# A change to a kernel

A Trainium2 kernel in raw Bass. Each change is traced through the code before it is run; then its result is given, and at the end why.

## The inputs

From the reference program:

~~~python
D_MODEL = 1024
BATCH = 1
SEQ = 256
DEPTH = 2
GRID_W = 64
CTX_LEN = 256
N_MIXERS = 2
N_SSD = (DEPTH + 1) // 2
N_ATT = DEPTH // 2
RMS_EPS = 1e-6
SSD_EXPAND = 2
SSD_INNER = SSD_EXPAND * D_MODEL
SSD_HEADDIM = 64
SSD_HEADS = SSD_INNER // SSD_HEADDIM
SSD_GROUPS = 4
SSD_STATE = 128
SSD_CONV = 5
SSD_CHUNK = 128
SSD_CONV_DIM = SSD_INNER + 2 * SSD_GROUPS * SSD_STATE
SSD_IN_DIM = SSD_INNER + SSD_CONV_DIM + 2 * SSD_HEADS
DA_HEADS = D_MODEL // 128
DA_HEAD_DIM = 64
DA_V_DIM = 2 * DA_HEAD_DIM
DA_IN_DIM = DA_HEADS * (4 * DA_HEAD_DIM + DA_V_DIM)
Q_BLOCK = 128
ROPE_BASE = 10000.0
N_EXPERTS = 16
N_GROUPS = 4
EXPERTS_PER_GROUP = N_EXPERTS // N_GROUPS
TOP_K = 2
D_EXPERT = D_MODEL // 2
kernel_name = "hybrid_ssd_diffattn_grouped_moe_dit"
F32 = jnp.float32
~~~

The reference program's inputs, by name, type and shape:

~~~text
x: float32 [1, 256, 1024]
c: float32 [1, 1024]
ctx: float32 [1, 256, 1024]
c_ctx: float32 [1024]
ada_w: float32 [2, 1024, 6144]
ada_b: float32 [2, 6144]
norm1_g: float32 [2, 1024]
norm2_g: float32 [2, 1024]
ssd_w_in: float32 [1, 1024, 5184]
ssd_conv_w: float32 [1, 5, 3072]
ssd_conv_b: float32 [1, 3072]
ssd_dt_bias: float32 [1, 2, 32]
ssd_a_log: float32 [1, 2, 32]
ssd_d: float32 [1, 32]
ssd_norm_g: float32 [1, 2048]
ssd_w_out: float32 [1, 2048, 1024]
da_w_in: float32 [1, 1024, 3072]
da_q_norm: float32 [1, 2, 64]
da_k_norm: float32 [1, 2, 64]
da_lam_q: float32 [1, 2, 64]
da_lam_k: float32 [1, 2, 64]
da_sub_norm: float32 [1, 128]
da_w_out: float32 [1, 1024, 1024]
router_w: float32 [1024, 16]
router_b: float32 [16]
moe_w_gate: float32 [2, 16, 1024, 512]
moe_w_up: float32 [2, 16, 1024, 512]
moe_w_down: float32 [2, 16, 512, 1024]
~~~

## The kernel

This version passes the check below. Parts that the changes do not touch are left out, as marked.

~~~python
import math
from contextlib import ExitStack
import numpy as np
import concourse.bass as bass
from concourse import mybir
F32 = mybir.dt.float32
I32 = mybir.dt.int32
U32 = mybir.dt.uint32
ALU = mybir.AluOpType
ACT = mybir.ActivationFunctionType
AX = mybir.AxisListType
P = 128
D = 1024
KD = D // P
TT = 4
T = TT * P
NB = 512
# ... lines 18 to 20 left out
INNER = 2048
# ... lines 22 to 31 left out
DA_H = 8
# ... lines 33 to 35 left out
NE = 16
NG = 4
EPG = NE // NG
DE = D // 2
CAP = P
BIG = 1.0e30
class Chain:
    def __init__(self, eng, sem):
        self.eng, self.sem, self.at, self.k = eng, sem, 0, 0
# ... lines 45 to 51 left out
        self.at, self.k, self.per = i * per + self.start, 0, per
# ... lines 53 to 55 left out
        self.at, self.k = 0, self.start + n * self.per
def rope_tables():
    t = np.arange(SEG)
    pos = np.stack([t // 64, t % 64], -1).astype(np.float32)
# ... lines 60 to 66 left out
def backbone(nc, x, c, ctx, c_ctx, ada_w, ada_b, norm1_g, norm2_g,
# ... lines 68 to 71 left out
    with es:
        def sb(name, shape, dt=F32):
            return es.enter_context(nc.sbuf_tensor(name, shape, dt))
        def sem(name):
            return es.enter_context(nc.semaphore(name))
        ring = sb("ring", [P, SLOTS, SLOT])
        X = sb("X", [P, TT, D])
        hT = sb("hT", [P, KD, T])
        ARENA = 18432
        arena = sb("arena", [P, ARENA])
        ident = sb("ident", [P, P])
        tri_up = sb("tri_up", [P, P])
# ... lines 84 to 87 left out
        psum = es.enter_context(nc.psum_tensor("psum", [P, 8, NB], F32))
# ... lines 89 to 92 left out
        def carve(base, at, *shape):
            n = int(np.prod(shape))
            v = base[:, at:at + n]
            if len(shape) == 2:
                v = v.rearrange("p (a b) -> p a b", a=shape[0])
            if len(shape) == 3:
                v = v.rearrange("p (a b c) -> p a b c", a=shape[0], b=shape[1])
            return v
# ... lines 101 to 147 left out
        dve_step = sem("dve_step")
# ... lines 149 to 230 left out
        class Norm:
# ... lines 232 to 243 left out
            def load(self, eng, wait):
                eng.dma_start(self.gb, row(self.g)).then_inc(self.s["par_in"], 16)
                wait(eng)
                for cd in self.conds:
                    eng.dma_start(self.A[:, cd - self.conds[0], :], mod_row(self.layer, self.vs + 1, cd)).then_inc(self.s["par_in"], 16)
# ... lines 249 to 265 stand in the diff
                    act.wait_ge(*self.src_ready[n])
                act.activation(self.junk, self.src[:, t, :], ACT.Square, accum_out=ss[:, t:t + 1]).then_inc(self.s["sumsq"], 1)
                act.wait_ge(self.s["sumsq"], self.at["sumsq"] + n + 1)
            def transposed_out(self, act, n):
                t = self.tiles[n]
                if self.store:
                    act.wait_ge(self.s["h_ready"], self.at["h_ready"] + n + 1)
                    act.dma_start(self.h_d[n * P:(n + 1) * P, :], self.h[:, n % 2, :]).then_inc(self.stored[n % 2], 16)
                act.wait_ge(self.s["h_T"], self.at["h_T"] + n + 1)
                for hf in range(2):
                    act.activation(hT[:, 4 * hf:4 * hf + 4, t * P:(t + 1) * P],
                                   psum[:, 2 * (n % 2) + hf, :].rearrange("p (k t) -> p k t", k=4),
                                   ACT.Copy).then_inc(self.s["evac"], 1)
# ... lines 279 to 292 left out
            def tile(self, v, step, n):
# ... lines 294 to 309 left out
                else:
# ... lines 311 to 317 stand in the diff
                    pe.wait_ge(self.s["h_ready"], self.at["h_ready"] + n + 1)
                    if n >= 2:
                        pe.wait_ge(self.s["evac"], self.at["evac"] + 2 * (n - 1))
                    for k in range(KD):
                        m = pe.transpose(psum[:, 2 * (n % 2) + k // 4, (k % 4) * P:(k % 4 + 1) * P],
                                         self.h[:, n % 2, k * P:(k + 1) * P], ident[:, :])
                    m.then_inc(self.s["h_T"], 1)
        norm_a = Norm("norm_a", xa, 0, norm1_g[0], 0, range(TT), (0, 1), (Abc, Sbc, gbc, hbuf, junk), None)
        NT = INNER // P
        BCN = 8
# ... lines 328 to 353 left out
        S = carve(Xflat, 2816, 3, 2 * P)
# ... lines 355 to 408 left out
        wo_mm = sem("wo_mm")
# ... lines 410 to 412 left out
        def over(v, n):
            return v.rearrange("p (h o) -> p h o", o=1).broadcast_to([P, v.shape[1], n])
# ... lines 415 to 853 left out
        def wout_part(pe, n, k0, k1):
            t, half = WO[n]
            for k in range(k0, k1):
                pe.wait_ge(yT_ready, k + 1)
                mm = pe.matmul(psum[:, wout_bank(n), :], yT[:, k, t * P:(t + 1) * P], slot((4 + k // KD, k // KD)[half], KD)[:, k % KD, :],
                               start=(k == 0), stop=(k == NT - 1))
            return mm
# ... lines 861 to 865 left out
        def wout_tensor(pe):
# ... lines 867 to 871 left out
            for n in range(1, 2 * TT):
                if n == 2:
                    for kk in range(2):
# ... lines 875 to 892 stand in the diff
            moe0.norm.prepare(v, step)
# ... lines 894 to 896 left out
            for n, (t, half) in enumerate(WO):
# ... lines 898 to 902 left out
                                            op0=ALU.mult, op1=ALU.mult))
# ... lines 904 to 909 stand in the diff
# ... lines 910 to 925 left out
# ... lines 926 to 934 stand in the diff
                self.conds = (0, 1) if nt == 4 else (1,)
                self.groups = order
                G = self.ng = len(order)
                assert sorted(r for g in order for r in g) == list(range(NE))
# ... lines 939 to 950 stand in the diff
                phases += [(G - 1, 2)]
# ... lines 952 to 961 left out
# ... lines 962 to 970 stand in the diff
# ... lines 971 to 976 left out
# ... lines 977 to 983 stand in the diff
                self.y_rows = self.y_d[0:self.main, :].rearrange("(p g) d -> g p d", g=G)
                self.norm = Norm(f"{tag}_norm", X, layer, norm2_g[layer], 3, self.tiles, self.conds, norm_bufs, norm_before)
                self.norm.store, self.norm.stored, self.norm.stored_at, self.norm.h_d = True, self.row_stored, self.at["rows"], self.h_d
                self.norm.split = True
# ... lines 988 to 997 stand in the diff
                self.topi = k(nt, 8).bitcast(U32)
# ... lines 999 to 1004 left out
                self.pos = k(2, nt).bitcast(I32)
# ... lines 1006 to 1015 stand in the diff
# ... lines 1016 to 1018 left out
            def router_load(self, eng):
                eng.dma_start(self.rw, router_w.rearrange("(p k) e -> p k e", p=P)).then_inc(self.s["router_in"], 16)
                eng.dma_start(self.rb, row(router_b)).then_inc(self.s["router_in"], 16)
# ... lines 1022 to 1034 stand in the diff
                for k in range(KD):
# ... lines 1036 to 1128 stand in the diff
                step(tt(out=self.ws, in0=self.w[:, 0, :], in1=self.w[:, 1, :], op=ALU.add))
                step(v.reciprocal(self.ws, self.ws))
                for k in range(2):
# ... lines 1132 to 1148 stand in the diff
                        pool.wait_ge(self.s["h_T_mm"], self.at["h_T_mm"] + n - 1)
                    pool.indirect_dma_start(out=hg[:, n % 2, :], out_offset=None, in_=self.h_d,
                                            in_offset=bass.IndirectOffsetOnAxis(ap=self.idx[:, n:n + 1], axis=0)).then_inc(self.g_in[n % 2], 16)
            def weights(self, e, m):
                w_ = (moe_w_gate, moe_w_up, moe_w_down)[m][self.layer, bass.ds(e, 1)]
                return w_.rearrange("o (p k) n -> p (o k) n", p=P), (KD, KD, KE)[m]
            def sync_first(self, sp, waits):
                for i in range(SLOTS):
                    for w_ in waits[i]:
                        sp.wait_ge(*w_)
                    m, r = self.seq[i]
# ... lines 1160 to 1166 stand in the diff
                    if r not in expert:
# ... lines 1168 to 1183 left out
            def gate_or_up(self, pe, n, j, m):
                self.product(pe, n, m, 2 + m, hgT[:, j]).then_inc((self.s["gate_mm"], self.s["up_mm"])[m], 1)
            def u_transpose(self, pe, n, j):
                pe.wait_ge(self.s["u_ready"], self.at["u_ready"] + n + 1)
                for k in range(KE):
                    m = pe.transpose(psum[:, 4, k * P:(k + 1) * P], us[:, j, k * P:(k + 1) * P], ident[:, :])
# ... lines 1190 to 1197 stand in the diff
            def tokens_transpose(self, pe, n, j):
                pe.wait_ge(self.g_in[j], self.at["g_in"][j] + 16 * (n // 2) + 16)
                if n:
                    pe.wait_ge(self.s["hgT_a"], self.at["hgT_a"] + n)
                    pe.wait_ge(self.s["hgT_b"], self.at["hgT_b"] + n)
# ... lines 1203 to 1205 left out
            def tensor(self, pe):
                s, at, G = self.s, self.at, self.ng
                self.tokens_transpose(pe, 0, 0)
                pe.wait_ge(s["hgT_a"], at["hgT_a"] + 1)
                pe.wait_ge(s["hgT_b"], at["hgT_b"] + 1)
                self.gate_or_up(pe, 0, 0, 0)
                self.tokens_transpose(pe, 1, 1)
                self.gate_or_up(pe, 0, 0, 1)
                for n in range(G - 1):
                    j = n % 2
                    pe.wait_ge(s["hgT_a"], at["hgT_a"] + n + 2)
                    pe.wait_ge(s["hgT_b"], at["hgT_b"] + n + 2)
                    pe.wait_ge(s["silu"], at["silu"] + n + 1)
                    self.gate_or_up(pe, n + 1, 1 - j, 0)
                    self.u_transpose(pe, n, j)
                    if n + 2 < G:
                        self.tokens_transpose(pe, n + 2, j)
                    self.gate_or_up(pe, n + 1, 1 - j, 1)
                    self.down(pe, n, j)
                self.u_transpose(pe, G - 1, (G - 1) % 2)
                self.down(pe, G - 1, (G - 1) % 2)
# ... lines 1227 to 1232 left out
            def scalar(self, act):
                s, at = self.s, self.at
                def tokens(n):
                    dst, src = self.copy_tokens(act, n, n % 2, 0)
                    act.activation(dst, src, ACT.Copy).then_inc(s["hgT_a"], 1)
                def silu(n):
                    act.wait_ge(s["gate_mm"], at["gate_mm"] + n + 1)
                    act.activation(u[:, n % 2, :], psum[:, 2, :], ACT.Silu).then_inc(s["silu"], 1)
                def rows_out(n):
                    j = n % 2
# ... lines 1243 to 1250 stand in the diff
                tokens(1)
                for n in range(self.ng):
                    if n + 1 < self.ng:
                        silu(n + 1)
                    if n + 2 < self.ng:
                        tokens(n + 2)
                    rows_out(n)
            def vector(self, v):
# ... lines 1259 to 1261 left out
                    v.tensor_copy(dst, src).then_inc(s["hgT_b"], 1)
# ... lines 1263 to 1271 left out
                for n in range(self.ng):
                    j = n % 2
                    v.wait_ge(s["uT_mm"], at["uT_mm"] + n + 1)
                    v.tensor_copy(uT[:, j, :, :], psum[:, 4, :].rearrange("p (k c) -> p k c", k=KE)).then_inc(s["uT_ready"], 1)
# ... lines 1276 to 1279 left out
                    v.wait_ge(s["down_mm"], at["down_mm"] + n + 1)
# ... lines 1281 to 1287 stand in the diff
                    with eng.Fori(0, self.nt) as r:
# ... lines 1289 to 1297 left out
            def pool_more(self, pool):
                o = self.o
                def body(e, r, n):
                    pool.wait_ge(o["pe"], 4 * n + 1)
                    pool.dma_start(self.idx[:, 0:1], self.tok_d[self.main:self.rows, :].rearrange("(r p e) o -> r e p o", e=NE, p=P)[bass.ds(r, 1), bass.ds(e, 1)]
                                   .rearrange("a b p o -> (a b p) o"), allow_slow_non_contiguous=True).then_inc(o["idx"], 16)
                    pool.wait_ge(o["idx"], 16 * n + 16)
                    pool.sem_inc(o["turn"], 1)
# ... lines 1306 to 1311 stand in the diff
                    self.combine_pool(pool, self.y_d)
                with pool.Else():
                    self.combine_pool(pool, self.y_d[0:self.main, :])
            def tensor_more(self, pe):
                o = self.o
                def body(e, r, n):
# ... lines 1318 to 1332 left out
                    for half in range(2):
                        for k in range(KE):
                            m = pe.matmul(psum[:, 5 + half, :], uT[:, 0, k, :], slot(self.slots[2], KE)[:, k, half * NB:(half + 1) * NB],
# ... lines 1336 to 1343 stand in the diff
                o = self.o
# ... lines 1345 to 1373 left out
            def combine_pool(self, pool, table):
                s, at = self.s, self.at
                for j in range(2):
                    pool.wait_ge(self.row_stored[j], self.end["rows"][j])
                for m, n in enumerate(self.back_order):
                    if m >= 2:
                        pool.wait_ge(s["combined"], at["combined"] + m - 1)
                    for k in range(2):
# ... lines 1382 to 1388 stand in the diff
                s, at = self.s, self.at
# ... lines 1390 to 1398 left out
                v.tensor_tensor(out=X[:, t, :], in0=X[:, t, :], in1=c0, op=ALU.add).then_inc(s["combined"], 1)
        most = sb("most", [P, 1], I32)
# ... lines 1401 to 1407 stand in the diff
        v_tok = carve(arena, 6144, TT, D)
# ... lines 1409 to 1425 left out
        pk = carver(hflat, 0)
        pr = [pk(2, T) for _ in range(2)]
        attT = [pk(TT, P) for _ in range(2)]
        o_tok = carve(arena, 0, LT, D)
# ... lines 1430 to 1436 stand in the diff
                                "exp_done mixed p_T p_copied o_mm o_copied o_sq o_rms o_normed oT_mm oT_copied out_mm out_added gate_in").split()})
# ... lines 1438 to 1472 left out
        def att_tensor(pe):
# ... lines 1474 to 1544 left out
            for t in range(LT):
                for n in range(2):
# ... lines 1547 to 1549 left out
                    for k in range(KD):
# ... lines 1551 to 1556 stand in the diff
            for m_, (n, t) in enumerate(QKV):
# ... lines 1558 to 1667 left out
        moe1 = Moe("moe1", 1, range(2, TT),
                   ((0, 1), (2,), (4, 5), (6, 7), (8, 9), (10, 11), (3,), (12, 13), (14, 15)),
                   qkv_slot[2:6] + out_slot, [f + 1 + (s_ in out_slot) for s_, f in enumerate(qkv_fill)], moe0, norm_b,
                   (carve(arena, 10240, 1, D), carve(arena, 11264, 1, D), carve(arena, 12288, D), carve(arena, 13312, 3, D), carve(arena, 6144, D)))
        moe1.norm.src_ready = [(A["out_added"], 2 * n + 2) for n in range(LT)]
# ... lines 1673 to 1725 left out
        def _(act):
# ... lines 1727 to 1736 left out
            norm_a.scalar(act, lambda e: e.wait_ge(x_in, 32))
# ... lines 1738 to 1751 stand in the diff
        def _(v):
            step = Chain(v, dve_step)
            setup_vector(v, step)
# ... lines 1755 to 1761 stand in the diff
            for m in range(TT):
                moe0.combine_vector(v, step, m)
                if m:
# ... lines 1765 to 1771 stand in the diff
                moe1.combine_vector(v, step, m)
        @block.tensor
        def _(pe):
# ... lines 1775 to 1805 left out
~~~

## The check

Each version is built for the chip and then run in the instruction-level simulator with its race detector on. The run must end, and the outputs must be finite and agree with the reference within bounds. A version can fail by a data race, a semaphore race, a deadlock, NaN or inf, wrong values, a read of memory that it has not written, or a refusal by the build. The simulator fills memory that was never written with NaN and refuses most reads of bytes that still belong to an earlier tile. The race detector takes semaphore waits and drains, with what follows from them, as order. Queue order serves between TensorE's matmuls and transposes, except in the row-tile case below; on another engine it does not order a compute instruction's write after an earlier compute instruction's read, whatever the distance. It also counts as data races, when nothing orders them, two engines on one PSUM bank and 32-partition quadrant, reads included; two matmuls from different row tiles of one tiling mode into one bank and quadrant; and two Pool instructions in which different Q7 cores both read or both write the same 16 partitions, the cores being counted from each operand's start partition. A wait on an engine's compute instruction covers its earlier compute instructions. Most reads of SBUF or PSUM bytes last written under another tensor's name are refused, padding included.

## Change 1, to the kernel above

~~~diff
--- before.py
+++ after.py
@@ -249,17 +249,11 @@
                     eng.dma_start(self.S[:, cd - self.conds[0], :], mod_row(self.layer, self.vs, cd)).then_inc(self.s["par_in"], 16)
             def scalar(self, act, wait):
                 wait(act)
-                N_ = len(self.tiles)
-                for n in range(N_):
-                    self.square(act, n)
-                    if self.early:
-                        for m in {0: (), 1: (0, 1)}.get(n, (n,)):
-                            self.transposed_out(act, m)
-                    elif n >= 2:
+                for n in range(len(self.tiles) + 2):
+                    if n < len(self.tiles):
+                        self.square(act, n)
+                    if n >= 2:
                         self.transposed_out(act, n - 2)
-                if not self.early:
-                    for n in range(max(N_ - 2, 0), N_):
-                        self.transposed_out(act, n)
             def square(self, act, n):
                 t = self.tiles[n]
                 if self.src_ready:
@@ -311,7 +305,6 @@
                     v.tensor_tensor(out=h, in0=h, in1=shift, op=ALU.add).then_inc(self.s["h_ready"], 1)
             split = False
             store = False
-            early = False
             src_ready = None
             def tensor(self, pe, part=None):
                 for n in part or range(len(self.tiles)):
@@ -875,18 +868,19 @@
                         wait_full(pe, kk, 1)
                 if n >= 3:
                     pe.wait_ge(wo_added, n - 1)
-                wout_part(pe, n, 0, NT).then_inc(wo_mm, 1)
+                wout_part(pe, n, 0, KD)
+                if n == 7:
+                    moe0.logits_part(pe, 1)
+                wout_part(pe, n, KD, NT).then_inc(wo_mm, 1)
                 if n == 4:
                     moe0.norm.tensor(pe, (0, 1))
                     pe.wait_ge(moe0.s["router_in"], 48)
                 if n == 5:
-                    moe0.logits(pe, 0)
-                    moe0.logits(pe, 1)
+                    moe0.logits_part(pe, 0)
                 if n == 6:
                     moe0.norm.tensor(pe, (2,))
-            moe0.logits(pe, 2)
             moe0.norm.tensor(pe, (3,))
-            moe0.logits(pe, 3).then_inc(moe0.s["logits_mm"], 1)
+            moe0.logits_part(pe, 2)
         def wout_vector(v, step):
             v.wait_ge(rs_mm, 1)
             v.tensor_scalar(ss[:, 0:TT], psum[:, 3, 0:TT], 1.0 / INNER, EPS, ALU.mult, ALU.add).then_inc(y_ms, 1)
@@ -904,6 +898,10 @@
                 v.tensor_tensor(out=X[:, t, part], in0=X[:, t, part], in1=tmp, op=ALU.add).then_inc(wo_added, 1)
                 if half:
                     moe0.norm.tile(v, step, t)
+                if n == 6:
+                    moe0.route_vector(v, step, 0)
+            for p in (1, 2):
+                moe0.route_vector(v, step, p)
         hg = carve(arena, 8192, 2, D)
         hgT = carve(arena, 10240, 2, KD, P)
         u = carve(arena, 12288, 2, DE)
@@ -926,9 +924,10 @@
         def expand(v, n):
             return v.rearrange("p a (b o) -> p a b o", o=1).broadcast_to([P, v.shape[1], v.shape[2], n])
         NPRE = 2
+        M_READY, AB_READY, IDX_READY, PERM_READY, POS_READY = range(1, 6)
         class Moe:
             def __init__(self, tag, layer, tiles, order, slots, fills, before, norm_before, norm_bufs):
-                self.bank = 7 if len(tiles) == TT else 5
+                self.bank = 7 if len(tiles) == TT else 4
                 self.back_order = (2, 3, 0, 1) if len(tiles) == TT else (0, 1)
                 self.layer, self.tiles, self.nt, self.slots, self.fills = layer, list(tiles), len(tiles), slots, fills
                 nt = self.nt
@@ -939,12 +938,12 @@
                 self.main = G * P
                 self.rows = self.main + nt * P * NE
                 revkey = [NE - 1 - e + (100000 * (NPRE - e) if e < NPRE else 0) for e in range(NE)]
-                cap, base = [0] * NE, [0] * NE
+                cap, lanes, grp = [0] * NE, [0] * NE, [0] * NE
                 for g, ranks in enumerate(order):
                     for lane, r in enumerate(ranks):
-                        cap[r] = P // len(ranks)
-                        base[r] = lane * (P // len(ranks)) * G + g
-                self.tab_d = nc.inline_tensor(np.array([revkey, cap, base], np.float32), f"{tag}_tab_d").ap()
+                        cap[r], lanes[r], grp[r] = P // len(ranks), lane * (P // len(ranks)), g
+                self.tab_d = nc.inline_tensor(np.array([revkey, cap, lanes, grp], np.float32), f"{tag}_tab_d").ap()
+                self.parts = ((0, 2), (2, 3), (3, 4)) if nt == 4 else ((0, 1), (1, 2))
                 phases = [(0, 0), (0, 1)]
                 for n in range(1, G):
                     phases += [(n, 0), (n, 1), (n - 1, 2)]
@@ -962,9 +961,9 @@
                 self.last_slots = [self.place[t_[1:]][0] for t_ in self.taken[-SLOTS:]]
                 self.end_fills = loads
                 halves = [(G + 1) // 2, G // 2]
-                counts = dict(router_in=48, table_zeroed=16, logits_mm=1, pool_const=4, consts=1, perm_ready=1,
-                              rank_mm=1, pos_ready=1, scattered=32 * nt, idx_in=16, h_T_mm=G, hgT_a=G, hgT_b=G, gate_mm=G, silu=G,
-                              up_mm=G, u_ready=G, uT_mm=G, uT_ready=G, down_mm=G, ya=G + 1, yb=G + 1, gates_in=16 * len(self.conds), combined=nt)
+                counts = dict(router_in=48, table_zeroed=16, logits_mm=len(self.parts), sig=len(self.parts), pool_const=4, consts=2,
+                              route_done=5, rank_mm=2, h_T_mm=G, hgT_a=G, hgT_b=G, gate_mm=G, silu=G,
+                              up_mm=G, u_ready=G, uT_mm=G, uT_ready=G, down_mm=G, ya=G, yb=G, gates_in=16 * len(self.conds), combined=nt)
                 if before is None:
                     self.s = dict(**{n: sem(f"moe_{n}") for n in counts})
                     self.at = dict(**{n: 0 for n in counts}, rows=(0, 0), g_in=(0, 0), back_in=0)
@@ -977,7 +976,7 @@
                 self.end = dict(**{n: self.at[n] + c_ for n, c_ in counts.items()}, back_in=self.at["back_in"] + 16 * nt,
                                 rows=tuple(self.at["rows"][j] + 16 * (nt // 2 + halves[j]) for j in range(2)),
                                 g_in=tuple(self.at["g_in"][j] + 16 * halves[j] for j in range(2)))
-                self.o = dict(**{n: sem(f"{tag}_more_{n}") for n in "weights idx turn rows pe act dve stored".split()})
+                self.o = dict(**{n: sem(f"{tag}_more_{n}") for n in "weights scat idx turn rows pe act dve stored".split()})
                 self.h_d = nc.dram_tensor(f"{tag}_h_d", [P * nt, D], F32).ap()
                 self.tok_d = nc.dram_tensor(f"{tag}_tok_d", [self.rows, 1], I32).ap()
                 self.y_d = nc.dram_tensor(f"{tag}_y_d", [self.rows, D], F32).ap()
@@ -988,10 +987,13 @@
                 k = carver(arena, 16384)
                 self.rw = k(KD, NE)
                 self.rb = k(NE)
-                self.tab = k(3, NE)
+                self.tab = k(4, NE)
                 self.strict = k(P)
-                self.iota = k(NE)
-                self.sc, self.bi, self.m, self.pre, self.oh1, self.oh2, self.t16 = (k(nt, NE) for _ in range(7))
+                self.iota128 = k(P)
+                self.iota = self.iota128[:, 0:NE]
+                self.sc, self.bi, self.m, self.pre, self.t16 = (k(nt, NE) for _ in range(5))
+                self.oh12 = k(2 * nt, NE)
+                self.oh1, self.oh2 = self.oh12[:, 0:nt, :], self.oh12[:, nt:2 * nt, :]
                 self.pair = k(nt * NG, 6)
                 self.gpad = k(nt, 8)
                 self.top = k(nt, 8)
@@ -1006,10 +1008,17 @@
                 self.tok = k(nt).bitcast(I32)
                 self.idx = k(G).bitcast(I32)
                 self.zero = k(self.rows // P).bitcast(I32)
-                self.iint = k(NE).bitcast(I32)
-                self.key, self.rank, self.cap, self.base, self.permf = (k(NE) for _ in range(5))
+                self.iint = k(P).bitcast(I32)
+                self.key, self.rank, self.base, self.permf = (k(NE) for _ in range(4))
+                self.cle = k(3, NE)
+                self.cap, self.lane, self.grp = (self.cle[:, n, :] for n in range(3))
                 self.perm = k(NE).bitcast(I32)
-                self.grid, self.hit = k(NE, NE), k(NE, NE)
+                self.slotv, self.grpv, self.tokf = k(2 * nt), k(2 * nt), k(nt)
+                self.onehot_g = k(2 * nt, G)
+                self.onehot_s = carve(arena, 10240, 2 * nt, P)
+                self.grid, self.hit = carve(arena, 11264, NE, NE), carve(arena, 11520, NE, NE)
+                self.grid3 = carve(arena, 11776, 3, NE, NE)
+                self.prod = carve(arena, 11264, 2 * nt, NE)
             def fill(self, m, r):
                 return self.place[(m, r)]
             def used(self, i):
@@ -1022,13 +1031,14 @@
                 eng.dma_start(self.tab.rearrange("p a e -> p (a e)"), row(self.tab_d.rearrange("a e -> (a e)"))).then_inc(self.s["router_in"], 16)
             def router_pool_start(self, pool, step):
                 nt = self.nt
-                pool.iota(self.iint, pattern=[[1, NE]], base=0, channel_multiplier=0).then_inc(self.s["pool_const"], 1)
+                pool.iota(self.iint, pattern=[[1, P]], base=0, channel_multiplier=0).then_inc(self.s["pool_const"], 1)
                 pool.iota(self.tok, pattern=[[P, nt]], base=0, channel_multiplier=1).then_inc(self.s["pool_const"], 1)
                 pool.memset(self.zero, 0).then_inc(self.s["pool_const"], 1)
                 pool.memset(self.gpad, -BIG).then_inc(self.s["pool_const"], 1)
                 pool.wait_ge(self.s["pool_const"], self.at["pool_const"] + 4)
                 pool.dma_start(self.tok_d.rearrange("(p n) o -> p (n o)", p=P), self.zero).then_inc(self.s["table_zeroed"], 16)
-                pool.tensor_copy(self.iota, self.iint).then_inc(self.s["consts"], 1)
+                pool.tensor_copy(self.iota128, self.iint).then_inc(self.s["consts"], 1)
+                pool.tensor_copy(self.tokf, self.tok).then_inc(self.s["consts"], 1)
             def logits(self, pe, n):
                 t0 = self.tiles[0]
                 pe.wait_ge(self.norm.s["evac"], self.norm.at["evac"] + 2 * (n + 1))
@@ -1036,93 +1046,122 @@
                     m = pe.matmul(psum[:, self.bank, n * NE:(n + 1) * NE], hT[:, k, (t0 + n) * P:(t0 + n + 1) * P], self.rw[:, k, :],
                                   start=(k == 0), stop=(k == KD - 1))
                 return m
+            def logits_part(self, pe, p):
+                for n in range(*self.parts[p]):
+                    m = self.logits(pe, n)
+                m.then_inc(self.s["logits_mm"], 1)
             def router_tensor(self, pe):
                 s, at, nt = self.s, self.at, self.nt
-                if not self.norm.early:
-                    pe.wait_ge(s["router_in"], at["router_in"] + 48)
-                    for n in range(nt + 1):
-                        if n < nt:
-                            self.norm.tensor(pe, (n,))
-                        if n:
-                            m = self.logits(pe, n - 1)
-                    m.then_inc(s["logits_mm"], 1)
-                pe.wait_ge(s["yb"], at["yb"] + 1)
+                pe.wait_ge(s["route_done"], at["route_done"] + M_READY)
                 flat = "p t e -> p (t e)"
                 pe.matmul(psum[:, 6, 0:nt * NE], self.strict, self.m.rearrange(flat), start=True, stop=False)
                 pe.matmul(psum[:, 6, 0:nt * NE], ones[:, :], self.pre.rearrange(flat), start=False, stop=True)
                 pe.matmul(psum[:, 6, 128:128 + NE], ones[:, :], self.t16[:, 0, :], start=True, stop=True).then_inc(s["rank_mm"], 1)
-            def router_scalar(self, act):
-                s, at, nt = self.s, self.at, self.nt
-                act.wait_ge(s["logits_mm"], at["logits_mm"] + 1)
-                act.activation(self.sc.rearrange("p t e -> p (t e)"), psum[:, self.bank, 0:nt * NE], ACT.Sigmoid).then_inc(s["ya"], 1)
-            def router_vector(self, v, step):
+                pe.wait_ge(s["route_done"], at["route_done"] + AB_READY)
+                for n in range(2 * nt):
+                    m = pe.matmul(psum[:, 6, 256:256 + self.ng], self.onehot_s[:, n, :], self.onehot_g[:, n, :],
+                                  start=(n == 0), stop=(n == 2 * nt - 1))
+                m.then_inc(s["rank_mm"], 1)
+            def sigmoid_part(self, act, p):
+                n0, n1 = self.parts[p]
+                act.wait_ge(self.s["logits_mm"], self.at["logits_mm"] + p + 1)
+                act.activation(self.sc[:, n0:n1, :].rearrange("p t e -> p (t e)"), psum[:, self.bank, n0 * NE:n1 * NE],
+                               ACT.Sigmoid).then_inc(self.s["sig"], 1)
+            def many(self, x_, n):
+                return x_.rearrange("p (o e) -> p o e", o=1).broadcast_to([P, n, x_.shape[1]])
+            def route_vector(self, v, step, p):
                 s, at, nt = self.s, self.at, self.nt
                 tt = v.tensor_tensor
-                def many(x_):
-                    return x_.rearrange("p (o e) -> p o e", o=1).broadcast_to([P, nt, x_.shape[1]])
-                v.wait_ge(s["consts"], at["consts"] + 1)
-                v.wait_ge(s["router_in"], at["router_in"] + 48)
-                v.wait_ge(s["ya"], at["ya"] + 1)
-                step(tt(out=self.bi, in0=self.sc, in1=many(self.rb), op=ALU.add))
-                b = self.bi.rearrange("p t (g e) -> p (t g) e", g=NG)
-                step(tt(out=self.pair[:, :, 0:2], in0=b[:, :, 0:4:2], in1=b[:, :, 1:4:2], op=ALU.add))
-                step(tt(out=self.pair[:, :, 2:4], in0=b[:, :, 0:2], in1=b[:, :, 2:4], op=ALU.add))
-                step(tt(out=self.pair[:, :, 4:5], in0=b[:, :, 0:1], in1=b[:, :, 3:4], op=ALU.add))
-                step(tt(out=self.pair[:, :, 5:6], in0=b[:, :, 1:2], in1=b[:, :, 2:3], op=ALU.add))
-                step(v.tensor_reduce(out=self.gpad[:, :, 0:NG], in_=self.pair.rearrange("p (t g) s -> p t g s", g=NG), axis=AX.X, op=ALU.max))
-                for n in range(nt):
+                n0, n1 = self.parts[p]
+                nn, tl = n1 - n0, slice(n0, n1)
+                if p == 0:
+                    v.wait_ge(s["consts"], at["consts"] + 2)
+                    v.wait_ge(s["router_in"], at["router_in"] + 48)
+                    step(tt(out=self.strict, in0=tri_up[:, :], in1=ident[:, :], op=ALU.subtract))
+                    step(v.memset(self.pre[:, 0, :], 0.0))
+                v.wait_ge(s["sig"], at["sig"] + p + 1)
+                bi = self.bi[:, tl, :]
+                step(tt(out=bi, in0=self.sc[:, tl, :], in1=self.many(self.rb, nn), op=ALU.add))
+                b = bi.rearrange("p t (g e) -> p (t g) e", g=NG)
+                pair = self.pair[:, NG * n0:NG * n1, :]
+                step(tt(out=pair[:, :, 0:2], in0=b[:, :, 0:4:2], in1=b[:, :, 1:4:2], op=ALU.add))
+                step(tt(out=pair[:, :, 2:4], in0=b[:, :, 0:2], in1=b[:, :, 2:4], op=ALU.add))
+                step(tt(out=pair[:, :, 4:5], in0=b[:, :, 0:1], in1=b[:, :, 3:4], op=ALU.add))
+                step(tt(out=pair[:, :, 5:6], in0=b[:, :, 1:2], in1=b[:, :, 2:3], op=ALU.add))
+                step(v.tensor_reduce(out=self.gpad[:, tl, 0:NG], in_=pair.rearrange("p (t g) s -> p t g s", g=NG), axis=AX.X, op=ALU.max))
+                for n in range(n0, n1):
                     step(v.max(self.top[:, n, :], self.gpad[:, n, :]))
                     step(v.max_index(self.topi[:, n, :], self.top[:, n, :], self.gpad[:, n, :]))
-                step(v.tensor_copy(self.gi, self.topi[:, :, 0:1]))
-                step(tt(out=self.gmask, in0=many(self.iota[:, 0:NG]), in1=self.gi.broadcast_to([P, nt, NG]), op=ALU.is_equal))
-                g4 = expand(self.gmask, EPG)
+                step(v.tensor_copy(self.gi[:, tl, :], self.topi[:, tl, 0:1]))
+                gm = self.gmask[:, tl, :]
+                step(tt(out=gm, in0=self.many(self.iota[:, 0:NG], nn), in1=self.gi[:, tl, :].broadcast_to([P, nn, NG]), op=ALU.is_equal))
+                step(v.tensor_scalar(gm, gm, -1.0, BIG, ALU.add, ALU.mult))
                 split = "p t (g e) -> p t g e"
-                step(tt(out=self.bi.rearrange(split, g=NG), in0=self.bi.rearrange(split, g=NG), in1=g4, op=ALU.mult))
-                step(v.tensor_scalar(self.gmask, self.gmask, -1.0, BIG, ALU.add, ALU.mult))
-                step(tt(out=self.bi.rearrange(split, g=NG), in0=self.bi.rearrange(split, g=NG), in1=g4, op=ALU.add))
-                for n in range(nt):
+                step(tt(out=bi.rearrange(split, g=NG), in0=bi.rearrange(split, g=NG), in1=expand(gm, EPG), op=ALU.add))
+                for n in range(n0, n1):
                     step(v.max(self.top[:, n, :], self.bi[:, n, :]))
                     step(v.max_index(self.topi[:, n, :], self.top[:, n, :], self.bi[:, n, :]))
-                step(v.tensor_copy(self.e1, self.topi[:, :, 0:2]))
+                step(v.tensor_copy(self.e1[:, tl, :], self.topi[:, tl, 0:2]))
                 for k, oh in enumerate((self.oh1, self.oh2)):
-                    step(tt(out=oh, in0=many(self.iota), in1=self.e1[:, :, k:k + 1].broadcast_to([P, nt, NE]), op=ALU.is_equal))
-                step(tt(out=self.m, in0=self.oh1, in1=self.oh2, op=ALU.add))
-                step(v.memset(self.pre[:, 0, :], 0.0))
-                for n in range(1, nt):
-                    step(tt(out=self.pre[:, n, :], in0=self.pre[:, n - 1, :], in1=self.m[:, n - 1, :], op=ALU.add))
-                step(tt(out=self.t16[:, 0, :], in0=self.pre[:, nt - 1, :], in1=self.m[:, nt - 1, :], op=ALU.add))
-                tt(out=self.strict, in0=tri_up[:, :], in1=ident[:, :], op=ALU.subtract).then_inc(s["yb"], 1)
+                    step(tt(out=oh[:, tl, :], in0=self.many(self.iota, nn), in1=self.e1[:, tl, k:k + 1].broadcast_to([P, nn, NE]), op=ALU.is_equal))
+                step(tt(out=self.m[:, tl, :], in0=self.oh1[:, tl, :], in1=self.oh2[:, tl, :], op=ALU.add))
+                for n in range(n0, min(n1, nt - 1)):
+                    step(tt(out=self.pre[:, n + 1, :], in0=self.pre[:, n, :], in1=self.m[:, n, :], op=ALU.add))
+                if n1 == nt:
+                    tt(out=self.t16[:, 0, :], in0=self.pre[:, nt - 1, :], in1=self.m[:, nt - 1, :], op=ALU.add).then_inc(s["route_done"], 1)
+            def place_vector(self, v, step):
+                s, at, nt, G = self.s, self.at, self.nt, self.ng
+                tt = v.tensor_tensor
                 v.wait_ge(s["rank_mm"], at["rank_mm"] + 1)
                 counts = psum[:, 6, 128:128 + NE]
+                place = psum[:, 6, 0:nt * NE].rearrange("p (t e) -> p t e", t=nt)
                 def outer(x_):
                     return x_.rearrange("p (e o) -> p e o", o=1).broadcast_to([P, NE, NE])
                 def inner(x_):
                     return x_.rearrange("p (o e) -> p o e", o=1).broadcast_to([P, NE, NE])
+                def over_k(x_):
+                    return x_.rearrange("p (o t) e -> p o t e", o=1).broadcast_to([P, 2, nt, NE])
                 step(v.scalar_tensor_tensor(out=self.key, in0=counts, scalar=float(NE), in1=self.tab[:, 0, :], op0=ALU.mult, op1=ALU.add))
                 step(tt(out=self.grid, in0=inner(self.key), in1=outer(self.key), op=ALU.is_gt))
                 step(v.tensor_reduce(out=self.rank, in_=self.grid, axis=AX.X, op=ALU.add))
                 step(tt(out=self.hit, in0=outer(self.rank), in1=inner(self.iota), op=ALU.is_equal))
+                hit3 = self.hit.rearrange("p (o e) r -> p o e r", o=1).broadcast_to([P, 3, NE, NE])
+                tab3 = self.tab[:, 1:4, :].rearrange("p a (o r) -> p a o r", o=1).broadcast_to([P, 3, NE, NE])
+                step(tt(out=self.grid3, in0=hit3, in1=tab3, op=ALU.mult))
+                step(v.tensor_reduce(out=self.cle, in_=self.grid3, axis=AX.X, op=ALU.add))
+                step(tt(out=self.prod, in0=self.oh12, in1=self.many(self.grp, 2 * nt), op=ALU.mult))
+                step(v.tensor_reduce(out=self.grpv, in_=self.prod, axis=AX.X, op=ALU.add))
+                ohg = self.onehot_g
+                step(tt(out=ohg, in0=self.many(self.iota[:, 0:G], 2 * nt), in1=over(self.grpv, G), op=ALU.is_equal))
+                ohg4 = ohg.rearrange("p (k t) g -> p k t g", k=2)
+                tok4 = self.tokf.rearrange("p (o t u) -> p o t u", o=1, u=1).broadcast_to([P, 2, nt, G])
+                step(tt(out=ohg4, in0=ohg4, in1=tok4, op=ALU.mult))
+                step(tt(out=self.pre, in0=place, in1=self.many(self.cap, nt), op=ALU.subtract))
+                step(tt(out=self.bi, in0=place, in1=self.many(self.lane, nt), op=ALU.add))
+                step(v.tensor_scalar(self.t16, self.pre, 0.0, 1000.0, ALU.is_ge, ALU.mult))
+                step(tt(out=self.bi, in0=self.bi, in1=self.t16, op=ALU.add))
+                step(tt(out=self.prod.rearrange("p (k t) e -> p k t e", k=2), in0=self.oh12.rearrange("p (k t) e -> p k t e", k=2), in1=over_k(self.bi), op=ALU.mult))
+                step(v.tensor_reduce(out=self.slotv, in_=self.prod, axis=AX.X, op=ALU.add))
+                tt(out=self.onehot_s, in0=self.many(self.iota128, 2 * nt), in1=over(self.slotv, P), op=ALU.is_equal).then_inc(s["route_done"], 1)
+                v.wait_ge(s["rank_mm"], at["rank_mm"] + 2)
+                v.tensor_copy(self.idx, psum[:, 6, 256:256 + G]).then_inc(s["route_done"], 1)
                 step(tt(out=self.grid, in0=self.hit, in1=outer(self.iota), op=ALU.mult))
                 step(v.tensor_reduce(out=self.permf, in_=self.grid.rearrange("p e r -> p r e"), axis=AX.X, op=ALU.add))
-                v.tensor_copy(self.perm, self.permf).then_inc(s["perm_ready"], 1)
-                for x_, out_ in ((1, self.cap), (2, self.base)):
-                    step(tt(out=self.grid, in0=self.hit, in1=inner(self.tab[:, x_, :]), op=ALU.mult))
-                    step(v.tensor_reduce(out=out_, in_=self.grid, axis=AX.X, op=ALU.add))
+                v.tensor_copy(self.perm, self.permf).then_inc(s["route_done"], 1)
+                step(v.scalar_tensor_tensor(out=self.base, in0=self.lane, scalar=float(G), in1=self.grp, op0=ALU.mult, op1=ALU.add))
                 step(tt(out=self.key, in0=counts, in1=self.cap, op=ALU.subtract))
                 step(v.tensor_reduce(out=self.gi[:, 0, :], in_=self.key, axis=AX.X, op=ALU.max))
                 step(v.tensor_scalar(self.gi[:, 0, :], self.gi[:, 0, :], 0.0, None, ALU.max))
                 step(v.tensor_copy(most[:, :], self.gi[:, 0, :]))
-                place = psum[:, 6, 0:nt * NE].rearrange("p (t e) -> p t e", t=nt)
-                step(tt(out=self.pre, in0=place, in1=many(self.cap), op=ALU.subtract))
-                step(v.scalar_tensor_tensor(out=self.bi, in0=place, scalar=float(self.ng), in1=many(self.base), op0=ALU.mult, op1=ALU.add))
-                step(v.scalar_tensor_tensor(out=self.t16, in0=self.pre, scalar=float(NE), in1=many(self.iota), op0=ALU.mult, op1=ALU.add))
+                step(v.scalar_tensor_tensor(out=self.bi, in0=place, scalar=float(self.ng), in1=self.many(self.base, nt), op0=ALU.mult, op1=ALU.add))
+                step(v.scalar_tensor_tensor(out=self.t16, in0=self.pre, scalar=float(NE), in1=self.many(self.iota, nt), op0=ALU.mult, op1=ALU.add))
                 step(v.scalar_tensor_tensor(out=self.t16, in0=self.t16, scalar=float(self.main), in1=self.bi, op0=ALU.add, op1=ALU.subtract))
                 step(v.scalar_tensor_tensor(out=self.t16, in0=self.pre, scalar=0.0, in1=self.t16, op0=ALU.is_ge, op1=ALU.mult))
                 step(tt(out=self.bi, in0=self.bi, in1=self.t16, op=ALU.add))
                 for k, oh in enumerate((self.oh1, self.oh2)):
                     step(tt(out=self.t16, in0=oh, in1=self.bi, op=ALU.mult))
                     step(v.tensor_reduce(out=self.posf[:, k, :], in_=self.t16, axis=AX.X, op=ALU.add))
-                v.tensor_copy(self.pos, self.posf).then_inc(s["pos_ready"], 1)
+                v.tensor_copy(self.pos, self.posf).then_inc(s["route_done"], 1)
                 for k, oh in enumerate((self.oh1, self.oh2)):
                     step(tt(out=self.t16, in0=oh, in1=self.sc, op=ALU.mult))
                     step(v.tensor_reduce(out=self.w[:, k, :], in_=self.t16, axis=AX.X, op=ALU.add))
@@ -1132,17 +1171,16 @@
                     step(tt(out=self.w[:, k, :], in0=self.w[:, k, :], in1=self.ws, op=ALU.mult))
             def router_pool(self, pool):
                 s, at, nt = self.s, self.at, self.nt
-                pool.wait_ge(s["table_zeroed"], at["table_zeroed"] + 16)
-                pool.wait_ge(s["pos_ready"], at["pos_ready"] + 1)
-                for k in range(2):
-                    for n in range(nt):
-                        pool.indirect_dma_start(out=self.tok_d, out_offset=bass.IndirectOffsetOnAxis(ap=self.pos[:, k, n:n + 1], axis=0),
-                                                in_=self.tok[:, n:n + 1], in_offset=None).then_inc(s["scattered"], 16)
-                pool.wait_ge(s["scattered"], at["scattered"] + 32 * nt)
-                pool.dma_start(self.idx, self.tok_d[0:self.main, :].rearrange("(p g) o -> p (g o)", g=self.ng)).then_inc(s["idx_in"], 16)
-                pool.wait_ge(s["idx_in"], at["idx_in"] + 16)
                 for j in range(2):
                     pool.wait_ge(self.row_stored[j], self.at["rows"][j] + 16 * (nt // 2))
+                pool.wait_ge(s["route_done"], at["route_done"] + IDX_READY)
+            def scatter_tokens(self, pool):
+                pool.wait_ge(self.s["table_zeroed"], self.at["table_zeroed"] + 16)
+                for k in range(2):
+                    for n in range(self.nt):
+                        pool.indirect_dma_start(out=self.tok_d, out_offset=bass.IndirectOffsetOnAxis(ap=self.pos[:, k, n:n + 1], axis=0),
+                                                in_=self.tok[:, n:n + 1], in_offset=None).then_inc(self.o["scat"], 16)
+                pool.wait_ge(self.o["scat"], 32 * self.nt)
             def gathers(self, pool):
                 for n in range(self.ng):
                     if n >= 2:
@@ -1160,7 +1198,7 @@
                     src, a = self.weights(r, m)
                     load(sp, self.slots[i], src, a)
             def sync_rest(self, sp):
-                sp.wait_ge(self.s["perm_ready"], self.at["perm_ready"] + 1)
+                sp.wait_ge(self.s["route_done"], self.at["route_done"] + PERM_READY)
                 expert = {}
                 for i in range(SLOTS, 3 * NE):
                     m, r = self.seq[i]
@@ -1190,8 +1228,11 @@
                 m.then_inc(self.s["uT_mm"], 1)
             def down(self, pe, n, j):
                 pe.wait_ge(self.s["uT_ready"], self.at["uT_ready"] + n + 1)
-                pe.wait_ge(self.s["ya"], self.at["ya"] + n + 1)
-                pe.wait_ge(self.s["yb"], self.at["yb"] + n + 1)
+                if n:
+                    pe.wait_ge(self.s["ya"], self.at["ya"] + n)
+                    pe.wait_ge(self.s["yb"], self.at["yb"] + n)
+                else:
+                    pe.wait_ge(self.s["route_done"], self.at["route_done"] + POS_READY)
                 for half in range(2):
                     m = self.product(pe, n, 2, 5 + half, uT[:, j], slice(half * NB, (half + 1) * NB))
                 m.then_inc(self.s["down_mm"], 1)
@@ -1243,8 +1284,8 @@
                     act.wait_ge(s["down_mm"], at["down_mm"] + n + 1)
                     act.wait_ge(self.row_stored[j], self.at["rows"][j] + 16 * (n // 2) + 16 * (self.nt // 2))
                     act.activation(Yb[:, j, 0:NB], psum[:, 5, :], ACT.Copy).then_inc(s["ya"], 1)
-                    act.wait_ge(s["ya"], at["ya"] + n + 2)
-                    act.wait_ge(s["yb"], at["yb"] + n + 2)
+                    act.wait_ge(s["ya"], at["ya"] + n + 1)
+                    act.wait_ge(s["yb"], at["yb"] + n + 1)
                     act.dma_start(self.y_rows[n], Yb[:, j, :]).then_inc(self.row_stored[j], 16)
                 tokens(0)
                 silu(0)
@@ -1281,7 +1322,7 @@
                     v.wait_ge(self.row_stored[j], self.at["rows"][j] + 16 * (n // 2) + 16 * (self.nt // 2))
                     v.tensor_copy(Yb[:, j, NB:D], psum[:, 6, :]).then_inc(s["yb"], 1)
             def crowded(self, eng):
-                eng.wait_ge(self.s["pos_ready"], self.at["pos_ready"] + 1)
+                eng.wait_ge(self.s["route_done"], self.at["route_done"] + POS_READY)
                 return eng.value_load(most[0:1, 0:1], min_val=0, max_val=T) > 0
             def more(self, eng, body):
                 with eng.Fori(0, NE) as e:
@@ -1306,6 +1347,7 @@
                     pool.indirect_dma_start(out=hg[:, 0, :], out_offset=None, in_=self.h_d,
                                             in_offset=bass.IndirectOffsetOnAxis(ap=self.idx[:, 0:1], axis=0)).then_inc(o["rows"], 16)
                 with pool.If(self.crowded(pool)):
+                    self.scatter_tokens(pool)
                     self.more(pool, body)
                     pool.wait_ge(o["turn"], self.nt * NE)
                     pool.wait_ge(o["stored"], 16 * self.nt * NE)
@@ -1336,8 +1378,8 @@
                                           start=(k == 0), stop=(k == KE - 1))
                     m.then_inc(o["pe"], 1)
                 with pe.If(self.crowded(pe)):
-                    pe.wait_ge(self.s["ya"], self.at["ya"] + self.ng + 1)
-                    pe.wait_ge(self.s["yb"], self.at["yb"] + self.ng + 1)
+                    pe.wait_ge(self.s["ya"], self.at["ya"] + self.ng)
+                    pe.wait_ge(self.s["yb"], self.at["yb"] + self.ng)
                     pe.transpose(psum[:, 0, 0:P], ident[:, :], ident[:, :]).then_inc(o["pe"], 1)
                     self.more(pe, body)
             def scalar_more(self, act):
@@ -1382,7 +1424,7 @@
                         pool.indirect_dma_start(out=cg[:, 2 * (m % 2) + k, :], out_offset=None, in_=table,
                                                 in_offset=bass.IndirectOffsetOnAxis(ap=self.pos[:, k, n:n + 1], axis=0)).then_inc(self.back_in[m % 2], 16)
             def gates_load(self, eng):
-                eng.wait_ge(self.s["logits_mm"], self.at["logits_mm"] + 1)
+                eng.wait_ge(self.s["logits_mm"], self.at["logits_mm"] + len(self.parts))
                 for cd in self.conds:
                     eng.dma_start(GM[:, cd, :], mod_row(self.layer, 5, cd)).then_inc(self.s["gates_in"], 16)
             def combine_vector(self, v, step, m):
@@ -1401,7 +1443,6 @@
         moe0 = Moe("moe0", 0, range(TT),
                    ((0,), (1, 15), (2,), (7, 8), (3,), (9, 10), (4,), (11, 12), (5,), (13, 14), (6,)),
                    (4, 5, 0, 1, 2, 3), (2, 2, 1, 1, 2, 2), None, norm_a, (nA, nS, ngb, nh, njunk))
-        moe0.norm.early = True
         LT = 2
         q_tok = carve(arena, 0, LT, D)
         k_tok = carve(arena, 2048, TT, D)
@@ -1430,7 +1471,7 @@
         osq = carve(arena, 2048, D)
         oT = carve(arena, 3072, KD, LT * P)
         GA = carve(arena, 5120, D)
-        wtmp = pk(NB)
+        wtmp = carve(arena, 8192, NB)
         stat = [pk(8) for _ in range(2)]
         A = dict(**{n: sem(f"att_{n}") for n in
                                ("small_in lam_exp lam_exp2 const qkv_mm qkv_copied squared rms normed_q normed_k T_mm T_copied s_mm max_ready "
@@ -1551,6 +1592,12 @@
                         mm = pe.matmul(psum[:, 4 + 2 * n + t, :], oT[:, k, t * P:(t + 1) * P], slot(out_slot[n], KD)[:, k, :],
                                        start=(k == 0), stop=(k == KD - 1))
                     mm.then_inc(A["out_mm"], 1)
+                    if t and n == 0:
+                        moe1.norm.tensor(pe, (0,))
+                        pe.wait_ge(moe1.s["router_in"], moe1.at["router_in"] + 48)
+            moe1.logits_part(pe, 0)
+            moe1.norm.tensor(pe, (1,))
+            moe1.logits_part(pe, 1)
         def att_scalar(act):
             act.wait_ge(A["lam_exp"], 1)
             act.activation(lam2, lam2, ACT.Exp).then_inc(A["lam_exp2"], 1)
@@ -1738,14 +1785,27 @@
             act.wait_ge(pads_set, 1)
             fused_scalar(act)
             moe0.norm.src_ready = [(wo_added, n) for n in TILE_DONE]
-            moe0.norm.scalar(act, lambda e: None)
-            moe0.router_scalar(act)
+            for n in range(2):
+                moe0.norm.square(act, n)
+            for n in range(2):
+                moe0.norm.transposed_out(act, n)
+            moe0.norm.square(act, 2)
+            moe0.sigmoid_part(act, 0)
+            moe0.norm.transposed_out(act, 2)
+            moe0.norm.square(act, 3)
+            moe0.sigmoid_part(act, 1)
+            moe0.norm.transposed_out(act, 3)
+            moe0.sigmoid_part(act, 2)
             moe0.scalar(act)
             moe0.scalar_more(act)
             norm_b.scalar(act, lambda e: None)
             att_scalar(act)
-            moe1.norm.scalar(act, lambda e: None)
-            moe1.router_scalar(act)
+            moe1.norm.square(act, 0)
+            moe1.norm.transposed_out(act, 0)
+            moe1.norm.square(act, 1)
+            moe1.sigmoid_part(act, 0)
+            moe1.norm.transposed_out(act, 1)
+            moe1.sigmoid_part(act, 1)
             moe1.scalar(act)
             moe1.scalar_more(act)
         @block.vector
@@ -1755,7 +1815,7 @@
             norm_a.vector(v, step)
             fused_vector(v, step)
             wout_vector(v, step)
-            moe0.router_vector(v, step)
+            moe0.place_vector(v, step)
             moe0.vector(v)
             moe0.vector_more(v)
             norm_b.prepare(v, step)
@@ -1765,7 +1825,9 @@
                     norm_b.tile(v, step, m - 1)
             norm_b.tile(v, step, TT - 1)
             att_vector(v, step)
-            moe1.router_vector(v, step)
+            for p in range(2):
+                moe1.route_vector(v, step, p)
+            moe1.place_vector(v, step)
             moe1.vector(v)
             moe1.vector_more(v)
             for m in range(LT):
~~~

### Trace

1. Hunks in order.
 - `Norm.scalar`: loop rewritten, `early` removed.
 - `wout_tensor`: wout n=7 split at KD around `logits_part(pe, 1)`; parts 0 and 2 placed; bank 7, `logits_mm`.
 - `wout_vector`: `route_vector` for part 0 at n=6, parts 1 and 2 afterwards.
 - `Moe`: bank 5 to 4 for moe1; the table gains a row; `parts`; counts with `sig` and `route_done`; `scat` semaphore; new buffers in the 16384 region and at arena 10240 to 12544.
 - Pool start: `iota128`, `tokf`.
 - Router: token indices by a matmul in bank 6 columns 256 on; scatter only when crowded; `ya`/`yb` lose their offset of 1.
 - Attention: `wtmp` to arena 8192; moe1's norm and logits inside `att_tensor`. ACT and vector order written out.

2. `Norm.scalar`. For N=4 the new loop gives sq0, sq1, sq2, out0, sq3, out1, out2, out3. The old non-early branch gave the same. For N=2 both give sq0, sq1, out0, out1. norm_a and norm_b are unchanged.

3. Does the moe0 interleave deadlock? PE n=4 transposes tiles 0 and 1; ACT evacuates them (evac 4). PE n=5 `logits_part(0)` needs evac 2 and 4, then `logits_mm`=1. ACT runs `square(2)`, `sigmoid_part(0)` (sig=1), `transposed_out(2)`. Vector at n=6 adds, increments `wo_added`, then waits sig 1, which needs only PE n=5 and `square(2)`. `square(2)` needs adds already on the vector queue. PE n=7 needs `wo_added` 6, already passed. `logits_part(1)` needs evac 6: `transposed_out(2)` needs the transpose PE issued at n=6. Then `square(3)` waits on the adds of n=7, whose matmul follows `logits_part(1)`; that part does not need `square(3)`. Finally sigmoid 1, out 3, logits 2, sigmoid 2. No cycle appears.

4. Does PE write bank 7 while ACT reads it? `sigmoid_part(0)` reads columns 0:32; `logits(2)` writes the same bank and quadrants. `logits(2)` waits evac 6, incremented by ACT's `transposed_out(2)`, issued after `sigmoid_part(0)`; a wait on an engine's compute instruction covers its earlier compute instructions. `logits(3)` waits evac 8, after `sigmoid_part(1)`. Closed.

5. Can the logits' `start=True` spoil the open wout group of n=7? The Trainium skill's PSUM page says `first_mm` clears bits over its own bank only. `wout_bank` is left out, but the earlier code wrote logits 0 and 1 to bank 7 before wout 6 and 7 and read them after, so those wouts cannot own bank 7. The second call starts at k=8 with `start=False`, `stop` at k=15. Closed.

6. `route_vector`. moe0 p0 writes pre1 and pre2, p1 writes pre3, p2 forms `t16[0]=pre3+m3` with `route_done`=1. moe1: p0 writes pre1, p1 the total. pre0 is zeroed and `strict` written at p=0. The mask now only adds (mask-1)*BIG: the chosen group gets +0, others -1e30, so the top two are as before. gpad lanes 4 to 7 keep Pool's -BIG. `sc` slices are read only after their `sig` value.

7. `place_vector` counts: t16 1, `onehot_s` 2, idx 3, perm 4, pos 5, matching `M_READY` to `POS_READY`; `rank_mm` gets 2, `consts` 2, `logits_mm` and `sig` 3 then 2. moe1's bases follow from `self.end`.

8. Are the indices right? `cle[e]` is the sum over r of hit[e,r]*tab[r]: cap, lane, group of expert e. Slot = lane + place, plus 1000 when place >= cap, so an overflowed token matches no iota up to 127. lhsT is [token, slot], rhs [token, G] times token number: out[slot, g] is the token, and an empty slot gets 0 as the zeroed table gave. The 2*nt matmuls form one group, start at n=0. Old base was lane*G+g; the new `base` is lane*G+grp. `pre` (place minus cap) stays live for the later t16; `bi` is recomputed with base. Values agree.

9. Operands. At most three free dimensions occur (`tab3`: steps 16, 0, 1; `tok4`: 0, 1, 0), and each vector instruction has at most one PSUM input. The idx copy writes int32 into SBUF. Pool's two copies start at partition 0 after the `pool_const` wait, with different outputs.

10. Bank 6. PE's third group waits `AB_READY`, after vector's first reads of counts and place; vector then waits `rank_mm` 2. It reads counts and place again, so could `down(0)` overwrite bank 6? It now waits `POS_READY`, whose increment follows those reads. Bank 5 in moe0 and moe1 was read by vector earlier still. `down(n)` waits ya, yb >= n, the copies of n-1. `rows_out` waits n+1. The offsets agree.

11. Scratch overlap. onehot_s 10240 to 11264, grid 11264 to 11520, hit to 11776, grid3 to 12544, prod 11264 to 11392 for nt=4. prod is written after grid's read, and leaves hit intact for the later perm. hgT slot 1 covers grid and hit, which vector still uses after `IDX_READY`. Its writers follow `tokens_transpose(pe, 1, 1)`, which waits `hgT_b` 1, issued by vector after `place_vector`. hgT slot 0 covers onehot_s: its copies follow the gather, hence idx, hence `rank_mm` 2. u from 12288 follows `gate_mm`, also behind `hgT_b` 1. moe1's norm h starts at 13312, clear of grid3, so its store to `h_d` is not hit. moe0's `nh` is carved in left-out lines.

12. Space in the 16384 region for nt=4: 464 through iota128, 784 through t16, 1104 through topi, about 48 in left-out lines, 11+75+128 among the integers, ending near 1618 of 2048 words. It fits.

13. The zeroing DMA of `tok_d` is awaited only when crowded. Are its source bytes rewritten? moe0's `zero` sits near words 1175 to 1250; moe1's buffers end near 1166. Nothing printed writes there. In the crowded branch `scatter_tokens` waits `table_zeroed` and its own `scat` 32*nt; `crowded` has waited for pos.

14. Attention. After t=1, n=0 PE waits for moe1's `h_ready` 1. That needs `out_added` 2 (t=0, banks 4 and 6), ACT's `square(0)`, and vector's tile 0. The placement of that tile in `att_vector` is left out; `src_ready` of 2n+2 shows per-tile readiness. The `router_in` wait depends on a load whose issue point is left out. Bank 4 logits wait evac 2, after vector read bank 4; bank 5 would still be unread. `logits_part(1)` waits evac 4, after `sigmoid_part(0)`. u_transpose on bank 4 follows `route_done`, hence sig 2.

15. hT is now evacuated while the last out add runs. Old wtmp at hflat 3072 to 3584 overlapped columns 256 to 512 of k=6; it has moved. stat at 3072 to 3088 lies in columns 0 to 16, which tiles 2 and 3 do not write. pr and attT users precede `h_T` on PE and `h_ready` on vector. wtmp at 8192 lies in v_tok tile 2, read by PE before `out_mm`. The junk at 6144 to 7168 is clear of it, and the gather into hg waits `IDX_READY`. Closed for the printed uses.

16. Weighing: no printed line yields a fault. The riskiest accesses are bank 7 shared by logits and sigmoid, closed by `pe.wait_ge(self.norm.s["evac"], self.norm.at["evac"] + 2 * (n + 1))`, and the scratch under hgT, closed by `hgT_b`. What remains is in left-out lines: the tile order in `att_vector`, the moe0 norm buffers. The forecast is a pass.

Verdict before the run: it passes the check (chance of passing: 77 in 100).

### Result

The version passed the check.

## Why change 1 passed

A near version failed with a data race:

~~~text
RaceCondition: Single-core race (core 0)
WRITE(hT) without proper synchronization with prior op READ(hT) which is DVE instruction #654, but this WRITE is only synchronized with DVE instructions through #652.
Prior Instruction I-4423 : DVE TensorTensor wait:S[dve_step]>=436 out=[dt.float32@X_set+3072:[[4096, 128], [1, 512]]] in=[dt.float32@X_set+3072:[[4096, 128], [1, 512]], dt.float32@hT_set+3072:[[4096, 128], [1, 512]]] op=AluOpType.add  update:S[att_out_added]++1
Current Instruction I-2773 : ACT Activation out=[dt.float32@hT_set+2304:[[4096, 128], [512, 4], [1, 128]]] in=[dt.float32@psum_set+512:[[4096, 128], [1, 512]], 0, 1, 0] func=ActivationFunctionType.Copy  update:S[norm_evac]++1
~~~

From that version to this one:

~~~diff
--- before.py
+++ after.py
@@ -1472,5 +1472,5 @@
         oT = carve(arena, 3072, KD, LT * P)
         GA = carve(arena, 5120, D)
-        wtmp = pk(NB)
+        wtmp = carve(arena, 8192, NB)
         stat = [pk(8) for _ in range(2)]
         A = dict(**{n: sem(f"att_{n}") for n in
~~~

The easiest place to break was `hT`. The change lets PE transpose moe1's first tile after the `t=1`, `n=0` output matmul and puts ACT's `transposed_out(0)` before `square(1)`, so ACT can evacuate into `hT` while DVE still has output adds for the second tile.

The guarding line is `wtmp = carve(arena, 8192, NB)`. With `pk(NB)`, `wtmp` follows `pr` (2048 words) and `attT` (1024) in `hflat`, at words 3072 to 3584. That is the whole k=6 row of `hT`.

The near version's message names this pair. I-4423, DVE #654, adds `hT_set+3072`, 512 wide, into `X_set+3072`: the first half of tile 3. I-2773 is the ACT copy from `psum_set+512` to `hT_set+2304`: k=4 to 7, columns 256 to 384, so tile 2's second half. In row k=6 it writes 3328 to 3456, inside `wtmp`. ACT was ordered only after DVE #652.

Before the change, `moe1.norm.scalar` also followed attention, and for two tiles it ran `square(1)` before `transposed_out(0)`. `square(1)` waits on `src_ready[1]`, which is `out_added` at 4, so all four output adds were done before ACT wrote `hT`. The new ACT order drops that wait from in front of `transposed_out(0)`.

At arena 8192, `wtmp` lies in `v_tok`, outside `hT`. The rule, that such an overwrite needs semaphore order, comes from the stated check and the message.

On a chip. No chip run of this version is shown, and a pass in the simulator leaves that open.

The trace in hindsight. The forecast was right. Step 15 decided it: it found that the old `wtmp` overlapped row k=6 and had moved, which is the collision the near version reports. Step 15 spoke of "the last out add"; the pair reported is the add before it, the second tile's first half.

Step 16 ranked bank 7 and the `hgT` scratch as riskiest and left `wtmp` out. Steps 3, 5, 12 and 14 rested partly on left-out lines: `TILE_DONE`, `wout_bank`, some small buffers, the `router_in` load and `att_vector`.

The pass settles those for the simulator. The message also shows a later add (#654) behind the DVE point that ACT had waited for (#652), which fits step 14's per-tile order.

To carry over. When a change starts a normalised tile's transposes before the previous phase has finished its adds, compute the word range of every scratch buffer carved from the destination (here `hflat` under `hT`) and check that no evacuated column range meets one that another engine still reads.
